# A change to a kernel

A Trainium2 kernel in raw Bass. Each change is traced through the code before it is run; then its result is given, and at the end why.

## The inputs

From the reference program:

~~~python
D_MODEL = 1024
BATCH = 1
SEQ = 512
DEPTH = 2
DEC_BATCH = 8
DEC_SEQ = 1
PAST_LEN = 2048
PAGE_SIZE = 128
N_A_LAYERS = DEPTH // 2
N_B_LAYERS = DEPTH - N_A_LAYERS
GROUP_CH = 16
N_GROUPS = D_MODEL // GROUP_CH
STATE_P = 64
DT_MIN = 0.001
DT_MAX = 0.1
N_HEADS = 16
HEAD_NOPE = 64
HEAD_ROPE = 32
HEAD_V = 64
KV_RANK = 256
Q_RANK = 384
ROPE_BASE = 10000.0
Q_BLOCK = 128
D_FF = 2816
FFN_RES = 0.5
EPS = 1e-6
NEG_BIG = -1e30
kernel_name = "yoco_s5_mla_macaron_step"
~~~

The reference program's inputs, by name, type and shape:

~~~text
x_prompt: float32 [1, 512, 1024]
x_sample: float32 [8, 1, 1024]
state_s5_re: float32 [1, 8, 64, 64]
state_s5_im: float32 [1, 8, 64, 64]
cache_ckv: float32 [160, 128, 256]
cache_kpe: float32 [160, 128, 32]
page_table: int32 [8, 16]
ffn_norm: float32 [2, 2, 1024]
ffn_w_gate: float32 [2, 2, 1024, 2816]
ffn_w_up: float32 [2, 2, 1024, 2816]
ffn_w_down: float32 [2, 2, 2816, 1024]
mix_norm: float32 [2, 1024]
s5_a_re: float32 [1, 64, 64]
s5_a_im: float32 [1, 64, 64]
s5_log_dt: float32 [1, 64]
s5_b_re: float32 [1, 64, 64, 16]
s5_b_im: float32 [1, 64, 64, 16]
s5_c_re: float32 [1, 64, 16, 64]
s5_c_im: float32 [1, 64, 16, 64]
s5_d: float32 [1, 1024]
s5_w_glu_v: float32 [1, 1024, 1024]
s5_w_glu_g: float32 [1, 1024, 1024]
mla_w_dq: float32 [1, 1024, 384]
mla_q_norm: float32 [1, 384]
mla_w_uq: float32 [1, 384, 16, 96]
mla_qn_norm: float32 [1, 64]
mla_qr_norm: float32 [1, 32]
mla_w_o: float32 [1, 1024, 1024]
kv_in_norm: float32 [1024]
kv_w_dkv: float32 [1024, 288]
kv_c_norm: float32 [256]
kv_kpe_norm: float32 [32]
kv_w_uk: float32 [256, 16, 64]
kv_w_uv: float32 [256, 16, 64]
~~~

## The kernel

This version passes the check below. Parts that the changes do not touch are left out, as marked.

~~~python
import math
from contextlib import ExitStack
import numpy as np
import concourse.bass as bass
from concourse import mybir
F32 = mybir.dt.float32
F32R = mybir.dt.float32r
I32 = mybir.dt.int32
BF16 = mybir.dt.bfloat16
ALU = mybir.AluOpType
ACT = mybir.ActivationFunctionType
AX = mybir.AxisListType
P = 128
D = 1024
KD = D // P
# ... lines 16 to 25 left out
GC = 16
NS = 64
L = 8
# ... lines 29 to 36 left out
DQ = DN + DR
# ... lines 38 to 41 left out
QT = QR // P
PAST = 2048
PAGE = 128
NPG = PAST // PAGE
NPOOL = 160
SP_PG = 9
N_SP, N_POOL = 2 * SP_PG - 1, 2 * (NPG - SP_PG) + 1
# ... lines 49 to 85 left out
def constants():
# ... lines 87 to 100 left out
    for h in range(2):
        c[:, C_PAR + h] = (q // GC) % 2 == h
# ... lines 103 to 109 left out
    c[:NG, C_GRP:C_ALL] = np.arange(NG)[:, None] == np.arange(D)[None, :] // GC
# ... lines 111 to 151 left out
class Chain:
    def __init__(self, eng, sem):
        self.eng, self.sem, self.n = eng, sem, 0
    def __call__(self, ins):
        self.n = self.n + 1
        ins.then_inc(self.sem, 1)
        self.eng.wait_ge(self.sem, self.n)
def yoco_step(nc, inp, out):
# ... lines 160 to 163 left out
    with ctx:
        def take(scope, *tensors):
            return [scope.enter_context(nc.sbuf_tensor(*t)) for t in tensors]
        def sem(name):
            return ctx.enter_context(nc.semaphore(name))
        with ExitStack() as end:
            yo, yso = take(end, ("yo", [P, 4, D], F32), ("yso", [NB, D], F32))
        with ExitStack() as s:
            ctc, = take(s, ("ctc", [P, 2, NPAIR, L, GC], F32))
# ... lines 173 to 184 left out
        with ExitStack() as s:
# ... lines 186 to 192 left out
            with ExitStack() as a:
                u, xs, sn, wba = take(
                    a, ("u", [P, KD, TOK], F32), ("xs", [P, 2, NPAIR, NBK, NB8 + 1], F32),
                    ("sn", [P, 2, NPAIR, NB], F32), ("wba", [P, 2, L, P], F32))
        with ExitStack() as s:
            kt, ct, ct0, wb2, stmp, mu = take(
                s, ("kt", [P, 2, L, P], F32), ("ct", [P, 2, L, 2, P], F32), ("ct0", [P, 2, KD, P], F32),
# ... lines 200 to 230 left out
        ps = ctx.enter_context(nc.psum_tensor("ps", [P, 8, 512], F32))
# ... lines 232 to 236 left out
        s0r = sn[:, :, :, :].rearrange("p r n b -> p (r n b)").rearrange("p (j m) -> p j m", j=4)
        c0 = cT[:, :, :].rearrange("p r t -> p (r t)")[:, 0:2 * NPAIR * GC].rearrange("p (r n c) -> p r n c", r=2, n=NPAIR)
        be1 = cst[:, C_COS:C_COS + KD * P].rearrange("p (t m) -> p t m", t=KD)
        be = (be0[:, :, :], be1)
        ktc = sq[:, :, :].rearrange("p a t -> p (a t)")[:, 0:KD * P].rearrange("p (t j c) -> p t j c", t=KD, j=L)
        kfree = kpT[:, 0:512]
        s0 = tb[:, 1, 0:2 * NPAIR * NB].rearrange("p (r n b) -> p r n b", r=2, n=NPAIR)
        mu2 = rstc[:, 0:2 * 4 * NPAIR].rearrange("p (k w n) -> p k w n", k=2, w=4)
        xsf = rbc[0:2 * NPAIR, 0:P]
        ysa, ysb = (rbc[:, P * (1 + i):P * (1 + i) + KD * NB].rearrange("p (t b) -> p t b", t=KD) for i in range(2))
        bnat = tmpc[:, 0].rearrange("p r (n c) -> p r n c", c=GC)
        lam, lam_l, fac = prm(8, 2), prm(2, 2), prm(10, 2)
        lam_r, lam_i, fac_r, fac_i = (prm(8 + i) for i in range(4))
        hfirst = (h0[:, 0:HF, :], h0[:, HF:2 * HF, :])
        def wb(k):
            return wb2[:, :, :] if k % 3 == 2 else wba[:, k % 3]
        def plane(j):
            return bp[:, :, j, :, :].rearrange("p t r s -> p r t s")
        uv = cb[2][:, :, :].rearrange("p g r -> p (g r)")[:, 0:RT * NH * DV].rearrange("p (t m) -> p t m", t=RT)
        pb = ta[:, 0, 0:KB]
        pbT = ta[:, 1, 0:NQ * P].rearrange("p (m q) -> p m q", m=NQ)
        kbT = tb[:, 0, 0:4 * P].rearrange("p (g k) -> p g k", g=4)
        of = sq[:, 0, 0:NH // 2 * NB].rearrange("p (i b) -> p i b", b=NB)
        olat = sq[:, 1, 0:RT * NB * NH].rearrange("p (r b h) -> p r b h", r=RT, b=NB)
        ident = cst[:, C_ID:C_ID + P]
        cosT, sinT = cst[:, C_COS:C_COS + TOK], cst[:, C_SIN:C_SIN + TOK]
        w_in = [sem("w_in0"), sem("w_in1")]
        w_hi, w_lo, w_used = sem("w_hi"), sem("w_lo"), sem("w_used")
        x_in = [sem(f"x_in{j}") for j in range(5)]
        c_in, g_in, p_in, g_zero, filled = sem("c_in"), sem("g_in"), sem("p_in"), sem("g_zero"), sem("filled")
        id_in, gf_in, x_free = sem("ident_in"), sem("ffn_gain_in"), sem("x_free")
        g_tr, g_rdy, x_tr, x_upd, sq_rdy, ss_done = (sem(n) for n in ("g_tr", "g_rdy", "x_tr", "x_upd", "sq_rdy", "ss_done"))
        std_rdy, rstd_rdy, rb_rdy = sem("std_rdy"), sem("rstd_rdy"), sem("rb_rdy")
        xn_rdy, xh_rdy, xl_rdy = sem("xn_rdy"), sem("xh_rdy"), sem("xl_rdy")
        f_sig, f_g, f_u, f_t, f_h, f_hi, f_lo, g_sig = (sem(n) for n in ("f_sig", "f_g", "f_u", "f_t", "f_h", "f_hi", "f_lo", "g_sig"))
        m_zero, d_o2, t_in = sem("mla_zero"), sem("dec_o_head"), sem("trig_in")
        dch, ach, gch = sem("dch"), sem("ach"), sem("gch")
        pa, pd = sem("par_act"), sem("par_dve")
        s_in, s_s0, s_tr, s_u, s_z, s_w, s_e, s_ls, s_bb, s_bp, s_ctc, s_sb = (sem("s5_" + n) for n in (
            "in", "state_in", "tr", "u", "param_sb", "prepared", "param_ps", "lam_cols", "bb", "bp", "c_powers", "copied"))
        s_wb, s_x, s_xe, s_sc, s_sn, s_tp, s_ct, s_yp, s_ysp, s_y1, s_y2 = (sem("s5_" + n) for n in (
            "wb", "x", "x_sb", "scan", "sample", "taps_used", "ct", "y_ps", "ys_ps", "y", "y_sq"))
        s_kd, s_y3, s_y4, s_q5, s_q6, s_q7, s_fp, s_fe, s_fo = (sem("s5_" + n) for n in (
            "taps_d", "y_arg", "y_sig", "ys_out", "ys_hi", "ys_lo", "fin_ps", "fin", "fin_out"))
        k_ev, k_n, k_rot, k_rdy, k_ch, k_cl, k_op, k_oe, k_out = (sem("kv_" + n) for n in (
            "copied", "norm", "rot", "rdy", "hi", "lo", "out_ps", "out_sb", "out"))
        q_c, q_p, q_ev, q_ss, q_sd, q_rs, q_rb, q_ro, q_rot, q_rdy = (sem("q_" + n) for n in (
            "down", "tile", "copied", "ss", "std", "roots", "rb", "roped", "rot", "rdy"))
        l_in, l_tr, l_ev, l_q, l_qe, l_pe, l_s, l_rdy = (sem("lat_" + n) for n in (
            "in", "tr", "ev", "q", "q_sb", "qpe", "snew", "rdy"))
# ... lines 287 to 296 stand in the diff
        SQ = {"load": 0, "ffn00": 8, "glu": 16, "ffn01": 24, "c": 32, "kp": 34, "ffn10": 35, "dq": 43, "wo": 46}
        HID = {"ffn00": 0, "ffn01": NF, "ffn10": 2 * NF, "ffn11": 3 * NF}
        NORM = {"ffn00": 1, "s5": 2, "ffn01": 3, "kv": 4, "ckv": 5, "mla": 6, "ffn11": 7}
        GEN = {"ffn00": 0, "glu": 8, "ffn01": 16, "kv": 24, "ffn10": 32, "mla": 40, "ffn11": XQ + QT}
        GAIN = {"ffn00": G_FFN[0][0], "s5": G_MIX[0], "ffn01": G_FFN[0][1], "kv": G_KV, "ffn10": G_FFN[1][0],
                "mla": G_MIX[1], "ffn11": G_FFN[1][1]}
        NEXT = {"ffn01": "kv", "ffn10": "mla"}
        XN = {"glu": 0}
        XF = {"glu": 0, "kv": KD - 1, "wo": 2 * (KD - 1)}
        LAYER = {"ffn00": (0, 0), "ffn01": (0, 1), "ffn10": (1, 0), "ffn11": (1, 1)}
        KV = at["kv"]
        DQ0, UQ0, PR0, WO0 = at["dq"], at["uq"], at["quad"], at["wo"]
        def halves(ap):
            return ap.rearrange("p (h t) -> p h t", h=2)
        def banks(b, rows=P):
            return ps[0:rows, b:b + 2, 0:HALF]
        def pieces(cuts, size=QTR):
            got = []
            for t in range(-(-TOK // size)):
                a, e = t * size, min(t * size + size, TOK)
                for n, (lo, hi) in enumerate(cuts):
                    if max(a, lo) < min(e, hi):
                        got.append((t, max(a, lo), min(e, hi), n, max(a, lo) - lo))
            return got
        HALVES, SPLIT = pieces([(0, HALF), (HALF, TOK)]), pieces([(0, SEQ), (SEQ, TOK)])
        DEC = slice(HP * (NQ - 1), P)
        ROOT_ROWS, ROOT_COLS, DEC_RB, DEC_Q = 2, NH // 4 + 1, 1, NH // 4 + 1
        root_p, root_m = (sd[:, P * j:P * j + P].rearrange("p (t h) -> p t h", t=NQ) for j in range(2))
        def q_part(i):
            g, m = i // 3, (2, 0, 1)[i % 3]
            return g, m, NH // 2 + g if m == 2 else 2 * g + m
        def query_cols(par):
            def part(first, width, at_):
                def of_(buf, as_read=False):
                    rows = buf[par][:, 0:QT * 4 * DQ].rearrange("p (k m) -> p k m", k=QT)
                    if as_read:
                        return rows.rearrange("p k (h d) -> p k h d", d=DQ)[:, :, :, first:first + width]
                    return rows[:, :, at_:at_ + 4 * width].rearrange("p k (h d) -> p k h d", d=width)
                return of_
            def rotary(b):
                def of_(buf, as_read=False):
                    rows = buf[par][:, 0:QT * 4 * DQ].rearrange("p (k m) -> p k m", k=QT)
                    if as_read:
                        return rows.rearrange("p k (a b d) -> p k a b d", a=2, b=2)[:, :, :, b, DN:DQ]
                    return rows[:, :, 4 * DN + 2 * b * DR:4 * DN + 2 * (b + 1) * DR].rearrange("p k (a d) -> p k a d", a=2)
                return of_
            return part(0, DN, 0), rotary(0), rotary(1)
# ... lines 344 to 421 left out
        def _(sp):
# ... lines 423 to 430 left out
            def ffn(name):
                b, (l, h) = at[name], LAYER[name]
                par = b % 2
                gate = inp["ffn_w_gate"][l, h].rearrange("(k p) f -> p k f", p=P)
                up = inp["ffn_w_up"][l, h].rearrange("(k p) f -> p k f", p=P)
                down = inp["ffn_w_down"][l, h].rearrange("(k p) f -> p k f", p=P)
                def stage1(f, n):
                    load(n, par, gate[:, :, bass.ds(f * P, P)], KD)
                    load(n + 1, 1 - par, up[:, :, bass.ds(f * P, P)], KD)
                if name == "ffn00":
                    load_x(0)
                    load_x(1)
                    load(0, 0, gate[:, :, 0:P], KD)
                    load_x(2)
                    load_x(3)
                    load(1, 1, up[:, :, 0:P], KD)
                    stage1(1, 2)
                    for r, nm_ in enumerate(("re", "im")):
                        sp.dma_start(bnat[:, r], inp[f"s5_b_{nm_}"][0].rearrange("(n h) p c -> (h p) n c", h=2)).then_inc(s_in, 16)
                        sp.dma_start(plane(7)[:, r], inp[f"s5_c_{nm_}"][0].rearrange("(t g) c p -> (g c) t p", g=8)).then_inc(s_in, 16)
                    for half in range(2):
                        with sp.Fori(HF * half + 2 * (half == 0), HF * (half + 1)) as f:
                            stage1(f, f * 2 + half * KD)
                        for d in range(KD):
                            n = 2 * HF * (half + 1) + half * KD + d
                            load(n, n % 2, down[:, half * HF:half * HF + HF, d * P:d * P + P], HF)
                    return
                stage1(0, b)
                with sp.Fori(1, NF) as f:
                    stage1(f, f * 2 + b)
                with sp.Fori(0, KD) as d:
                    for half in range(2):
                        load(d * 2 + (b + 2 * NF + half), (b + half) % 2, down[:, half * HF:half * HF + HF, bass.ds(d * P, P)], HF)
            ffn("ffn00")
            b = at["glu"]
            gv = inp["s5_w_glu_v"][0].rearrange("(k p) f -> p k f", p=P)
            gg = inp["s5_w_glu_g"][0].rearrange("(k p) f -> p k f", p=P)
            load(b, b % 2, gv[:, :, 0:P], KD)
            load(b + 1, (b + 1) % 2, gg[:, :, 0:P], KD)
            sp.wait_ge(w_used, at["glu"])
            for r, nm_ in enumerate(("re", "im")):
                for j in range(2):
                    sp.dma_start(s0r[:, 2 * r + j, :], inp[f"state_s5_{nm_}"][0, 4 * j:4 * j + 4].rearrange(
                        "b (n h) p -> (b n) (h p)", h=2)).then_inc(s_s0, 16)
            sp.wait_ge(s_ct, 1)
            sp.wait_ge(s_kd, 1)
# ... lines 477 to 483 stand in the diff
                load(d * 2 + b, b % 2, gv[:, :, bass.ds(d * P, P)], KD)
                load(d * 2 + (b + 1), (b + 1) % 2, gg[:, :, bass.ds(d * P, P)], KD)
            ffn("ffn01")
            dkv = inp["kv_w_dkv"].rearrange("(k p) f -> p k f", p=P)
            for j in range(RT):
                load(KV + j, (KV + j) % 2, dkv[:, :, j * P:j * P + P], KD)
            sp.wait_ge(w_lo, KV + 1)
            for j in range(4):
                sp.dma_start(raw[(KV + 2) % 2][:, 0:KD * P].rearrange("p (k r m) -> p k r m", k=KD, r=4)[:, :, j, :],
                             dkv[:, :, R:R + DR]).then_inc(w_in[(KV + 2) % 2], 16)
            ffn("ffn10")
            dq = inp["mla_w_dq"][0].rearrange("(k p) f -> p k f", p=P)
            for j in range(QT):
                load(DQ0 + j, (DQ0 + j) % 2, dq[:, :, j * P:j * P + P], KD)
            uq = inp["mla_w_uq"][0].rearrange("(k p) h d -> p k (h d)", p=P)
            for j in range(2):
                load(UQ0 + j, (UQ0 + j) % 2, uq[:, :, j * 4 * DQ:(j + 1) * 4 * DQ], QT, 4 * DQ)
            sp.wait_ge(w_used, DQ0)
            sp.dma_start(uk[:, :, :], inp["kv_w_uk"].rearrange("(t p) h d -> p t (h d)", p=P)).then_inc(l_in, 16)
            for j in range(2, NH // 4):
                load(UQ0 + j, (UQ0 + j) % 2, uq[:, :, j * 4 * DQ:(j + 1) * 4 * DQ], QT, 4 * DQ)
            ukd = inp["kv_w_uk"].rearrange("(t p) h d -> p t (h d)", p=P)
            uvd = inp["kv_w_uv"].rearrange("(t p) h d -> p t (h d)", p=P)
            def load_quad(q):
                n, par = PR0 + q, (PR0 + q) % 2
                sp.wait_ge(w_lo, n - 1)
                for o, src in ((0, ukd), (2 * RT, uvd)):
                    sp.dma_start(raw[par][:, o * P:(o + 2 * RT) * P].rearrange("p (t m) -> p t m", t=RT),
                                 src[:, :, 2 * q * P:2 * (q + 1) * P]).then_inc(w_in[par], 16)
            wo = inp["mla_w_o"][0].rearrange("(k p) f -> p k f", p=P)
            load_quad(0)
            load_quad(1)
            def nope_rows(i):
                for h in range(2):
                    sp.dma_start(qs[0:DN, 2 * (i % 2) + h, :], qq[DN * h:DN * h + DN, i, 0:SEQ]).then_inc(a_qs[i % 2], 16)
            def rope_rows(i):
                sp.wait_ge(q_rdy, i // 2 + 1)
                for h in range(2):
                    r0 = DN * h + DR * (i % 2)
                    sp.dma_start(qs[DN:DQ, 2 * (i % 2) + h, :], qq[r0:r0 + DR, NH // 2 + i // 2, 0:SEQ]).then_inc(a_qs[i % 2], 16)
            number, pages = page_loader(sp, d_in, range(SP_PG), range(SP_PG - 1))
            sp.wait_ge(q_ev, NQT)
            nope_rows(0)
            sp.wait_ge(q_ss, NQT)
            for j in range(4):
                sp.dma_start(kk[DN:DQ, j, :], kpT[DN:DQ, 0:SEQ]).then_inc(a_kp, 16)
# ... lines 530 to 561 left out
        def _(act):
# ... lines 563 to 717 left out
            def c_columns():
                act.wait_ge(s_e, 3)
                act.wait_ge(s_w, W_LAM)
                for h in range(2):
                    for r in range(2):
                        src = ps[0:NS, 4 + 2 * r:6 + 2 * r, :].rearrange("p b (n h c) -> p (b n) h c", h=2, c=GC)
# ... lines 724 to 736 left out
                for h in range(2):
                    last = run(wb(k)[:, :, h * NS:h * NS + NS], bp[:, t, :, r, :], ACT.Copy, scale=cst[:, C_PAR + h:C_PAR + h + 1])
                last.then_inc(s_wb, 1)
            def chunk_inputs(t):
                act.wait_ge(s_x, 2 * t + 2)
                x_ps = ps[:, QP * (t % 2):QP * (t % 2) + QP, 0:2 * XW].rearrange("p q (r w) -> p r q w", r=2)
                for r in range(2):
                    x_b = x_ps[:, r, :, 0:NCH].rearrange("p q (b m) -> p q m b", m=NBK)
                    run(xs[:, r, QP * t:QP * t + QP, 1:NBK, 0:NB8], x_b[:, :, 0:NBK - 1, :], ACT.Copy)
                    run(xs[:, r, QP * t:QP * t + QP, 0, 1:NB8 + 1], x_b[:, :, NBK - 1, :], ACT.Copy)
                run(xsm[:, :, QP * t:QP * t + QP, :], x_ps[:, :, :, NCH:XW], ACT.Copy).then_inc(s_xe, 1)
            weights(0, 0)
            act.wait_ge(rb_rdy, NORM["s5"])
            run(rbc[:, 0:SEQ], ps[:, 6, :], ACT.Copy)
            run(rbc[:, SEQ:TOK], ps[:, 7, 0:NB], ACT.Copy).then_inc(s_sb, 1)
            act.wait_ge(s_e, 3 + KD)
            run(ktc.rearrange("p t j c -> p (t j c)").rearrange("p (b m) -> p b m", b=2), ps[:, 0:2, :], ACT.Copy).then_inc(s_sb, 1)
            weights(0, 1)
            act.wait_ge(s_tr, 1)
            run(s0[:, :, :, :], ps[:, 5, :].rearrange("p (r b n) -> p r n b", r=2, b=NB), ACT.Copy).then_inc(s_sb, 1)
            weights(1, 0)
            for t in range(KD):
                if t + 1 < KD:
                    weights(t + 1, 1)
                if t + 2 < KD:
                    weights(t + 2, 0)
                chunk_inputs(t)
            def out_matrices(t):
                act.wait_ge(s_ct, CT_0 if t == 2 else CT[t - 1])
                act.wait_ge(s_yp, t - 1)
                for h in range(2):
                    rows = slice(NS * h, NS * h + NS)
                    for r in range(2):
                        last = run(ct[rows, t % 2, :, r, :].rearrange("p j (q h c) -> p j q h c", q=QP, h=2)[:, :, :, h, :],
                                   ctc[rows, r, QP * t:QP * t + QP, :, :].rearrange("p q j c -> p j q c"), ACT.Copy)
                last.then_inc(s_ct, 1)
            def squared(t):
                act.wait_ge(s_yp, t + 1)
                if t == 0:
                    act.wait_ge(s_sn, 1)
                if t >= 2:
                    act.wait_ge(xl_rdy, GEN["glu"] + t - 1)
                run(tb[:, t % 2, 0:SEQ], ps[:, Y_BANK[t], :], ACT.Square, scale=math.sqrt(0.044715)).then_inc(s_y2, 1)
            def sigmoid(t):
                act.wait_ge(s_y3, t + 2)
                run(tb[:, t % 2, 0:SEQ], tb[:, t % 2, 0:SEQ], ACT.Sigmoid, scale=2.0 * math.sqrt(2.0 / math.pi)).then_inc(s_y4, 1)
            def hi_out(t):
# ... lines 784 to 807 stand in the diff
            out_matrices(5)
            act.wait_ge(s_fe, 1)
            for r in range(2):
                for j in range(2):
                    act.dma_start(out[4 + r][0].rearrange("b (n h) p -> n b (h p)", h=2)[16 * j:16 * j + 16],
                                  sn[:, :, :, :].rearrange("p r n b -> p (r n b)")[:, (2 * r + j) * P:(2 * r + j + 1) * P]).then_inc(s_fo, 16)
            squared(4)
            for t in range(5, KD):
                if t == KD - 1:
                    act.wait_ge(s_q5, 1)
                    act.wait_ge(s_ct, CT[KD - 1])
                    run(xh[:, :, SEQ:TOK], ysb, ACT.Copy).then_inc(s_q6, 1)
                squared(t)
                sigmoid(t - 1)
                hi_out(t - 1)
            sigmoid(KD - 1)
            hi_out(KD - 1)
            act.wait_ge(s_fp, 2)
            run(xsf, ps[0:2 * NPAIR, 7, P:2 * P], ACT.Copy).then_inc(s_fe, 1)
            act.wait_ge(s_fe, 2)
            for r in range(2):
                act.dma_start(out[2 + r][0, 0].rearrange("(n h) p -> n (h p)", h=2), xsf[NPAIR * r:NPAIR * r + NPAIR, :]).then_inc(s_fo, 16)
            act.dma_start(cst[:, C_COS:C_ST], inp["consts"][:, C_COS:C_ST]).then_inc(t_in, 16)
            his(g0 + 1)
            his(g0 + 2)
            for d in range(KD):
                if d < KD - 1:
                    his(g0 + 2 * d + 3)
                else:
                    high_freed("ffn01", "glu")
                act.wait_ge(w_used, g0 + 2 * d + 2)
                run(halves(tb[:, d % 2, :]), banks(5), ACT.Sigmoid).then_inc(g_sig, 1)
                if d == KD - 1:
                    act.wait_ge(x_upd, UPD["glu"] + KD)
                    high("ffn01", d)
                square(SQ["glu"] + d, d % 2, x[:, d, :], (x_upd, UPD["glu"] + d + 1))
                if d < KD - 1:
                    his(g0 + 2 * d + 4)
            ffn("ffn01")
            his(KV + 1)
            std(SQ["ffn01"] + KD, D, 5)
            his(KV + 2)
            his(KV + 3)
            high_freed("ffn10", "kv")
            act.wait_ge(w_used, KV + 3)
            high("ffn10", KD - 1)
            for k in range(RT + 1):
# ... lines 855 to 1009 left out
        def _(dve):
# ... lines 1011 to 1240 left out
            def output_power(j, ta_, tb_):
# ... lines 1242 to 1245 left out
                t0, t1 = (a.rearrange("p r (n c) -> p r n c", c=GC) for a in (ta_, tb_))
                src, dst = c0 if j == 1 else ctc[:, :, :, j - 2, :], ctc[:, :, :, j - 1, :]
                re, im = (lst[:, 0, i, :].unsqueeze(2).to_broadcast([P, NPAIR, GC]) for i in range(2))
# ... lines 1249 to 1263 left out
            same = stmp[:, 0, 0:GC]
            own(V.tensor_reduce(same, cst[:, C_ST:C_ST + NS].rearrange("p (k c) -> p c k", c=GC), AX.X, ALU.add))
            dd = stmp[:, 1, 0:KD * GC].rearrange("p (t c) -> p t c", c=GC)
            own(tt(dd, same.unsqueeze(1).to_broadcast([P, KD, GC]), gain[:, G_D:G_D + KD].unsqueeze(2).to_broadcast([P, KD, GC]), ALU.mult))
            dve.wait_ge(s_sb, SB_TAPS)
            tt(ktc[:, :, 0, :], ktc[:, :, 0, :], dd, ALU.add).then_inc(s_kd, 1)
            dve.wait_ge(s_kd, 1)
# ... lines 1271 to 1570 left out
        def _(pe):
# ... lines 1572 to 1590 left out
            def turn(dst, src, rows=P):
                return nc.tensor.transpose(dst, src, ident[0:rows, 0:rows])
            def sums(tick, par_, first, bank=4, rows=P, src=sq):
                pe.wait_ge(sq_rdy, tick + 1)
                for j in range(NQ):
                    got = mm(ps[HP * j:HP * j + HP, bank, 0:QTR], ones[0:rows, 0:HP], src[0:rows, par_, j * QTR:j * QTR + QTR],
# ... lines 1597 to 1813 left out
                got.then_inc(s_e, 1)
            def keep_busy():
                mm(ps[:, 3, :], ident, x[:, 0, 0:SEQ], start=True, stop=True, skip_group_check=True)
            def tap_products(t):
                if t == 0:
                    pe.wait_ge(s_w, W_BT)
                    pe.wait_ge(s_ctc, L - 1)
                    pe.wait_ge(x_upd, UPD["ffn00"] + KD - 1)
                c = t % 4 * P
                for r in range(2):
                    for q in range(QP):
                        cols, n = slice(32 * q, 32 * q + 32), QP * t + q
                        mm(ps[cols, t // 4, c:c + GC], be[r][:, t, cols], c0[:, r, n, :],
                           start=r == 0, stop=r == 1, skip_group_check=True)
                for r in range(2):
                    for q in range(QP):
                        cols, n = slice(32 * q, 32 * q + 32), QP * t + q
                        got = mm(ps[cols, t // 4, c + GC:c + L * GC], be[r][:, t, cols],
                                 ctc[:, r, n, 0:L - 1, :].rearrange("p j c -> p (j c)"),
                                 start=r == 0, stop=r == 1, skip_group_check=True)
                got.then_inc(s_e, 1)
            ffn_first()
            pe.wait_ge(s_s0, 64)
            for j in range(4):
                got = turn(ps[:, 5, j * P:j * P + P], s0r[:, j, :])
            got.then_inc(s_tr, 1)
            keep_busy()
            for t in range(KD):
                pe.wait_ge(s_u, t + 1)
                if t == 0:
                    pe.wait_ge(s_sb, SB_TAPS)
                    pe.wait_ge(x_upd, UPD["ffn00"] + KD)
                elif t == 1:
                    pe.wait_ge(s_sb, SB_STATE)
                else:
                    pe.wait_ge(s_xe, t - 1)
                for r in range(2):
                    k = 2 * t + r
                    pe.wait_ge(s_wb, k + 1)
                    for i in range(L):
                        for q in range(QP):
                            rows = slice(32 * q, 32 * q + 32)
                            mm(ps[:, QP * (t % 2) + q, r * XW:r * XW + NCH], wb(k)[rows, L - 1 - i, :], u[rows, t, i * NCH:(i + 1) * NCH],
                               start=i == 0, stop=i == L - 1, skip_group_check=True)
                    for q in range(QP):
                        rows = slice(32 * q, 32 * q + 32)
                        got = mm(ps[:, QP * (t % 2) + q, r * XW + NCH:(r + 1) * XW], wb(k)[rows, 0, :], u[rows, t, SEQ:TOK],
# ... lines 1861 to 1867 stand in the diff
                if t == 7:
                    pe.wait_ge(xn_rdy, XN["glu"] + 4)
                for j in range(L):
                    got = mm(ps[:, Y_BANK[t], j * NCH:SEQ], kt[:, t % 2, j, :], u[:, t, 0:(L - j) * NCH], start=j == 0, stop=False, skip_group_check=True)
                got.then_inc(s_tp, 1)
            def from_states(t):
                pe.wait_ge(s_ct, CT[t])
                pe.wait_ge(s_sc, t + 1)
                for i in range(L):
                    for r in range(2):
                        for q in range(QP):
                            cols = slice(32 * q, 32 * q + 32)
                            got = mm(ps[cols, Y_BANK[t], i * NCH:i * NCH + NCH].rearrange("p (b m) -> p b m", m=NBK), ct[:, t % 2, i, r, cols],
                                     xs[:, r, QP * t + q, :, 0:NB8].rearrange("p m b -> p b m"), start=False, stop=i == L - 1 and r == 1, skip_group_check=True)
                got.then_inc(s_yp, 1)
            def sample():
                pe.wait_ge(s_xe, KD)
                pe.wait_ge(s_ct, CT_0)
                pe.wait_ge(s_sn, 1)
                for t in range(KD):
                    for r in range(2):
                        for q in range(QP):
                            cols = slice(32 * q, 32 * q + 32)
                            got = mm(ps[cols, 7, NB * t:NB * t + NB], ct0[:, r, t, cols], sn[:, r, QP * t + q, :],
                                     start=r == 0, stop=r == 1, skip_group_check=True)
                got.then_inc(s_ysp, 1)
                for r in range(2):
                    for j in range(2):
                        got = turn(ps[:, 6, (2 * r + j) * P:(2 * r + j) * P + P], sn[:, r, 16 * j:16 * j + 16, :].rearrange("p n b -> p (n b)"))
                got.then_inc(s_fp, 1)
            taps(0)
            taps(1)
            sample()
            from_states(0)
            from_states(1)
            taps(2)
            from_states(2)
            taps(3)
            from_states(3)
            for t in range(4, KD):
                taps(t)
            for t in range(4, KD):
                from_states(t)
            pe.wait_ge(s_y1, 1)
            turn(ps[0:2 * NPAIR, 7, P:2 * P], xs[:, :, :, 0, NB8].rearrange("p r n -> p (r n)")).then_inc(s_fp, 1)
            g0, U, S = at["glu"], UPD["glu"], SQ["glu"]
            for d in range(KD):
# ... lines 1915 to 2019 left out
            def values(q, part):
# ... lines 2021 to 2023 left out
                for t in range(2):
                    rows = slice((2 * part + t) * P, (2 * part + t + 1) * P)
                    for r in range(RT):
                        for m, (w, c) in enumerate(terms):
                            at_ = (RT + r) * 2 * P
                            got = mm(ps[:, bank, t * 2 * P:(t + 1) * 2 * P], c[:, r, rows], w[par_][:, at_:at_ + 2 * P],
# ... lines 2030 to 2085 left out
                        got = mm(ps[DR * h:DR * h + DR, 2 + n, t * P:t * P + P], ident[:, row:row + 1].to_broadcast([P, DR]),
                                 rstc[:, P:2 * P], start=True, stop=True, skip_group_check=True)
                got.then_inc(q_rb, 1)
            def decode_roots():
                pe.wait_ge(q_rs, 1)
                pe.wait_ge(l_ev, NH // 2)
                pe.wait_ge(q_ro, NH // 4)
                for i in range(NQT):
                    w, r0, at_ = (DN, 2 * i, 2 * NB) if i < NH // 2 else (DR, 4 * (i - NH // 2), 3 * NB)
                    for h in range(P // w):
                        row = HP * (NQ - 1) + r0 + (h if w == DN else Q_POS[h])
                        got = mm(ps[w * h:w * h + w, 6, i * NB:i * NB + NB], ident[DEC, row:row + 1].to_broadcast([HP, w]),
                                 rstd[DEC, at_:at_ + NB], start=True, stop=True, skip_group_check=True)
                got.then_inc(q_rb, 1)
            def latent_queries():
                pe.wait_ge(q_ro, DEC_Q)
                for r in range(RT):
                    for i in range(NH // 2):
                        c = (r * (NH // 2) + i) * NB
                        for h in range(2):
                            got = mm(ps[:, 6 + h, c:c + NB], ukT[DN * h:DN * h + DN, i, r, :], qq[DN * h:DN * h + DN, i, SEQ:TOK],
                                     start=True, stop=True, skip_group_check=True)
                got.then_inc(l_q, 1)
            def new_scores():
                pe.wait_ge(l_qe, 1)
                pe.wait_ge(l_pe, 1)
                for r in range(RT):
                    mm(ps[0:NB, 6, 0:NB * HP], cT[:, r, SEQ:TOK], qlat[:, r, :, :].rearrange("p b h -> p (b h)"), start=r == 0, stop=False)
                got = mm(ps[0:NB, 6, 0:NB * HP], kpT[0:DR, SEQ:TOK], qpe[0:DR, :, 0, :], start=False, stop=True)
                got.then_inc(l_s, 1)
            keys(0)
            keys(1)
            decode_roots()
            spread_roots(0)
            pe.wait_ge(q_rs, ROOT_ROWS)
            turn(ps[:, 7, 0:P], rstc[:, 0:P]).then_inc(q_rot, 1)
            spread_roots(1)
            values(0, 0)
            spread_roots(2)
            spread_roots(3)
            pe.wait_ge(q_rdy, 2)
            latent_queries()
            values(0, 1)
            new_scores()
            for n in range(NSS):
                scores(0, n)
            def turned(b, q):
# ... lines 2133 to 2139 stand in the diff
                for s in range(4):
                    if q < 8:
                        src = cb[j][:, 4 * (q % 4) + s, (q // 4) * P:(q // 4) * P + P]
                    else:
                        src = kb[j][:, 4 * s:4 * s + 4, :].rearrange("p g e -> p (g e)")
                    got = turn(ps[:, (0, 1, 7)[n % 3], s * P:s * P + P], src)
                got.then_inc(d_t, 1)
            for i in range(NH // 2):
                more = i + 1 < NH // 2
                if more:
                    scores(i + 1, 0)
                if i >= 1:
                    weighted(i - 1)
                turned_probs(i, 0)
                if more:
                    scores(i + 1, 1)
                turned_probs(i, 1)
                if i + 2 < NH // 2:
                    keys(i + 2)
                if more:
                    scores(i + 1, 2)
                turned_probs(i, 2)
                if more:
                    scores(i + 1, 3)
                turned_probs(i, 3)
                if not more:
                    turned(0, 0)
                turned_probs(i, 4)
                if not more:
                    turned(0, 1)
                turned_probs(i, 5)
                if i + 2 < NH // 2:
                    values(i // 2 + 1, i % 2)
            for q in range(2, 6):
                turned(0, q)
            weighted(NH // 2 - 1)
            for q in range(6, 9):
                turned(0, q)
            def wo_half(d, half, k0, k1):
                pe.wait_ge(w_lo, WO0 + d + 1)
                hi_, lo_ = (wh[(WO0 + d) % 2], wl[(WO0 + d) % 2]) if d < 2 else (w4h[:, d - 2], w4l[:, d - 2])
                for k in range(k0, k1):
                    for m, (w, srcs_) in enumerate(((hi_, (xh, xl)), (lo_, (xh,)))):
                        for s, src in enumerate(srcs_):
                            got = mm(ps[:, d + 4 * half, 0:HALF], w[:, k * P:k * P + P], src[:, k, half * HALF:half * HALF + HALF],
                                     start=k == 0 and m == 0 and s == 0, stop=k == KD - 1 and m == 1)
# ... lines 2186 to 2264 left out
        def _(pool):
# ... lines 2266 to 2271 left out
            rows = [(0, 32, inp["ffn_norm"].rearrange("l s (k p) -> (l s k) p", p=P)),
# ... lines 2273 to 2277 left out
            for r0, n, src in rows:
# ... lines 2279 to 2319 left out
            for r in range(2):
                for h in range(2):
                    rows = slice(NS * h, NS * h + NS)
                    last = G.tensor_copy(be[r][rows].rearrange("p t (q h c) -> p t q h c", q=QP, h=2)[:, :, :, h, :],
                                         bnat[rows, r].rearrange("p (t q) c -> p t q c", q=QP))
# ... lines 2325 to 2347 left out
                m = 2 * m
                own(last)
            for k in range(2):
                src = mu2[:, 0] if k else mu[:, NBK - 1]
                t0, t1 = (kfree[:, 256 * i:256 * i + 2 * NPAIR].rearrange("p (r n) -> p r n", r=2) for i in range(2))
                T(t0, src[:, 0:1, :].to_broadcast([P, 2, NPAIR]), src[:, 0:2, :], ALU.mult)
                own(T(t1, src[:, 1:2, :].to_broadcast([P, 2, NPAIR]), src[:, 2:4, :], ALU.mult))
                own(T(mu2[:, k, 0:2, :], t0, t1, ALU.add))
                G.tensor_scalar(mu2[:, k, 2, :], mu2[:, k, 1, :], -1.0, None, ALU.mult)
                last = G.tensor_copy(mu2[:, k, 3, :], mu2[:, k, 0, :])
                if k == 0:
                    own(last)
            last.then_inc(s_w, 1)
            pool.wait_ge(w_used, at["glu"])
            G.memset(xs[:, :, :, 0, 0:1], 0.0)
            def out_matrices(t):
                if t >= 2:
                    pool.wait_ge(s_yp, t - 1)
                for h in range(2):
                    rows = slice(NS * h, NS * h + NS)
                    for r in range(2):
                        last = G.tensor_copy(ct[rows, t % 2, :, r, :].rearrange("p j (q h c) -> p j q h c", q=QP, h=2)[:, :, :, h, :],
                                             ctc[rows, r, QP * t:QP * t + QP, :, :].rearrange("p q j c -> p j q c"))
                last.then_inc(s_ct, 1)
                pool.wait_ge(s_ct, CT[t])
            pool.wait_ge(s_wb, 4)
            G.memset(kt[:, :, :, :], 0.0).then_inc(s_ct, 1)
            pool.wait_ge(s_ctc, L)
            for t in range(2):
                pool.wait_ge(s_wb, 4 * t + 8)
                own(G.memset(ct[:, t], 0.0))
                out_matrices(t)
            pool.wait_ge(s_wb, 2 * KD)
            own(G.memset(ct0[:, :, :, :], 0.0))
            for h in range(2):
                rows = slice(NS * h, NS * h + NS)
                for r in range(2):
                    last = G.tensor_copy(ct0[rows, r, :, :].rearrange("p t (q h c) -> p (t q) h c", q=QP, h=2)[:, :, h, :], c0[rows, r, :, :])
            last.then_inc(s_ct, 1)
            pool.wait_ge(s_ct, CT_0)
            pool.wait_ge(s_xe, KD)
            pool.wait_ge(s_sb, SB_STATE)
            half = kfree[:, 0:512].rearrange("p (r n b) -> p r n b", r=2, n=NPAIR)
            for i, dst in enumerate((sn[:, :, :, :], half)):
                for r in range(2):
                    last = T(dst[:, r], lst[:, 0, 2 * i + r, :].unsqueeze(2).to_broadcast([P, NPAIR, NB]), s0[:, i, :, :], ALU.mult)
# ... lines 2394 to 2399 stand in the diff
            pool.wait_ge(k_oe, 1)
            pool.dma_start(out[6][0].rearrange("(t p) r -> p t r", p=P), cko[:, :, 0:R]).then_inc(k_out, 16)
            pool.dma_start(out[7][0].rearrange("(t p) r -> p t r", p=P), cko[:, :, R:R + DR]).then_inc(k_out, 16)
            pool.dma_start(out[8][:, 0, :], cks[:, 0:R]).then_inc(k_out, 16)
            pool.dma_start(out[9][:, 0, :], cks[:, R:R + DR]).then_inc(k_out, 16)
            pool.wait_ge(x_upd, UPD["ffn10"] + KD)
            G.memset(qlat[:, :, :, :], 0.0)
            G.memset(qpe[:, :, :, :], 0.0).then_inc(m_zero, 1)
            number, pages = page_loader(pool, d_kin, range(SP_PG, NPG), range(SP_PG - 1, NPG))
            for b in range(AHEAD):
                number(b)
            for b in range(NB):
                pages(b)
INS = ["x_prompt", "x_sample", "state_s5_re", "state_s5_im", "cache_ckv", "cache_kpe", "page_table",
       "ffn_norm", "ffn_w_gate", "ffn_w_up", "ffn_w_down", "mix_norm",
       "s5_a_re", "s5_a_im", "s5_log_dt", "s5_b_re", "s5_b_im", "s5_c_re", "s5_c_im", "s5_d", "s5_w_glu_v", "s5_w_glu_g",
       "mla_w_dq", "mla_q_norm", "mla_w_uq", "mla_qn_norm", "mla_qr_norm", "mla_w_o",
       "kv_in_norm", "kv_w_dkv", "kv_c_norm", "kv_kpe_norm", "kv_w_uk", "kv_w_uv"]
OUTS = [(1, SEQ, D), (NB, 1, D), (1, 1, NG, NS), (1, 1, NG, NS), (1, NB, NG, NS), (1, NB, NG, NS),
        (1, SEQ, R), (1, SEQ, DR), (NB, 1, R), (NB, 1, DR)]
def kernel(**inputs):
    import concourse.bacc as bacc
    from concourse.bass_utils import run_bass_kernel_spmd
    nc = bacc.Bacc("TRN2", target_bir_lowering=False, num_devices=1)
    arrays = {name: np.ascontiguousarray(inputs[name]) for name in INS}
    arrays["consts"] = constants()
    inp = {name: nc.dram_tensor(name, a.shape, mybir.dt.from_np(a.dtype), kind="ExternalInput").ap()
           for name, a in arrays.items()}
    out = [nc.dram_tensor(f"out_{i}", shape, F32, kind="ExternalOutput").ap() for i, shape in enumerate(OUTS)]
    yoco_step(nc, inp, out)
    r = run_bass_kernel_spmd(nc, [arrays], core_ids=[0])
    return tuple(r.results[0][f"out_{i}"] for i in range(len(OUTS)))
~~~

## The check

Each version is built for the chip and then run in the instruction-level simulator with its race detector on. The run must end, and the outputs must be finite and agree with the reference within bounds. A version can fail by a data race, a semaphore race, a deadlock, NaN or inf, wrong values, a read of memory that it has not written, or a refusal by the build. The simulator fills memory that was never written with NaN and refuses most reads of bytes that still belong to an earlier tile.

## Change 1, to the kernel above

~~~diff
--- before.py
+++ after.py
@@ -287,10 +287,11 @@
         a_k, a_ke, a_v, a_ve, a_mk, a_s, a_m, a_e, a_p, a_t, a_te, a_to, a_o, a_oh, a_ol, a_kp = (sem("att_" + n) for n in (
             "k", "k_sb", "v", "v_sb", "mask", "s", "max", "exp", "p", "tr", "tr_a", "tr_d", "o", "oh", "ol", "kpe"))
         a_qs = [sem("att_qs0"), sem("att_qs1")]
-        d_in, d_kin = [sem(f"dec_in{j}") for j in range(3)], [sem(f"dec_kin{j}") for j in range(3)]
+        d_in, d_kin = [sem(f"dec_in{j}") for j in range(3)], [sem(f"pool_in{j}") for j in range(3)]
         d_uv, d_pt, d_t, d_ta, d_td, d_s, d_m, d_e, d_pt2, d_pe, d_o, d_oe, d_rt, d_w, d_we, d_ws, d_wp, d_l, d_fin, d_of, d_oh, d_ol = (
             sem("dec_" + n) for n in ("uv", "pt", "tr", "tr_a", "tr_d", "s", "max", "exp", "p_tr", "p_sb", "o", "o_sb", "rows",
                                       "logw", "w", "w_norm", "w_ps", "lat_ps", "fin", "of", "oh", "ol"))
+        s_kp, KP_ALL = d_kin[0:2], 3 * 16 * (P // GC // 2)
         s_kb = [sem("s5_taps_blocks0"), sem("s5_taps_blocks1")]
         y_tr, y_sb, y_out = sem("y_tr"), sem("y_sb"), sem("y_out")
         UPD = {"load": 0, "half": 8, "ffn00": 16, "glu": 24, "ffn01": 32, "ffn10": 40, "wo": 48, "ffn11": 56}
@@ -477,7 +478,7 @@
             for t in range(KD):
                 if t >= 2:
                     sp.wait_ge(s_tp, t - 1)
-                for g in range(P // GC):
+                for g in range(P // GC if t < 2 else P // GC // 2):
                     rows = slice(GC * g, GC * g + GC)
                     sp.dma_start(kt[rows, t % 2, :, rows], ktc[rows, t, :, :]).then_inc(s_kb[t % 2], 16)
             with sp.Fori(1, KD) as d:
@@ -784,24 +785,24 @@
                 act.wait_ge(xn_rdy, XN["glu"] + t + 1)
                 act.wait_ge(s_ct, CT[min(t + 1, KD - 1)])
                 run(xh[:, t, 0:SEQ], tb[:, t % 2, 0:SEQ], ACT.Copy).then_inc(xh_rdy, 1)
+            act.wait_ge(s_fp, 1)
+            run(sn[:, :, :, :].rearrange("p r n b -> p (r n b)"), ps[:, 6, :], ACT.Copy).then_inc(s_fe, 1)
+            out_matrices(2)
             act.wait_ge(s_y1, 1)
             run(ysb, ysa, ACT.Square, scale=math.sqrt(0.044715)).then_inc(s_y2, 1)
             act.wait_ge(s_y3, 1)
             run(ysb, ysb, ACT.Sigmoid, scale=2.0 * math.sqrt(2.0 / math.pi)).then_inc(s_y4, 1)
-            act.wait_ge(s_fp, 1)
-            run(sn[:, :, :, :].rearrange("p r n b -> p (r n b)"), ps[:, 6, :], ACT.Copy).then_inc(s_fe, 1)
-            out_matrices(2)
             squared(0)
+            out_matrices(3)
             sigmoid(0)
             hi_out(0)
-            out_matrices(3)
             squared(1)
             sigmoid(1)
             hi_out(1)
+            out_matrices(4)
             squared(2)
             sigmoid(2)
             hi_out(2)
-            out_matrices(4)
             squared(3)
             sigmoid(3)
             hi_out(3)
@@ -1861,7 +1862,9 @@
                                  start=True, stop=True, skip_group_check=True)
                     got.then_inc(s_x, 1)
             def taps(t):
-                pe.wait_ge(s_kb[t % 2], (t // 2 + 1) * 16 * (P // GC))
+                pe.wait_ge(s_kb[t % 2], 16 * (P // GC) + (t // 2) * 16 * (P // GC // 2))
+                if t >= 2:
+                    pe.wait_ge(s_kp[t % 2], (t // 2) * 16 * (P // GC // 2))
                 pe.wait_ge(s_xe, KD if t >= 4 else KD - 1)
                 if t == 6:
                     pe.wait_ge(s_fe, 1)
@@ -2133,7 +2136,7 @@
                 j, n = b % 3, b * 9 + q
                 if q == 0:
                     pe.wait_ge(d_in[j], (b // 3 + 1) * 16 * N_SP)
-                    pe.wait_ge(d_kin[j], (b // 3 + 1) * 16 * N_POOL)
+                    pe.wait_ge(d_kin[j], (b // 3 + 1) * 16 * N_POOL + (KP_ALL if j < 2 else 0))
                 if n >= 3:
                     b0, q0 = divmod(n - 3, 9)
                     pe.wait_ge(d_td if q0 % 2 else d_ta, (4 if q0 % 2 else 5) * b0 + q0 // 2 + 1)
@@ -2394,6 +2397,14 @@
             own(last)
             own(T(sn[:, :, :, :], sn[:, :, :, :], half, ALU.add))
             T(sn[:, :, :, :], sn[:, :, :, :], xsm[:, :, :, :], ALU.add).then_inc(s_sn, 1)
+            pool.wait_ge(s_kd, 1)
+            def tap_blocks(t):
+                pool.wait_ge(s_tp, t - 1)
+                for g in range(P // GC // 2, P // GC):
+                    rows = slice(GC * g, GC * g + GC)
+                    pool.dma_start(kt[rows, t % 2, :, rows], ktc[rows, t, :, :]).then_inc(s_kp[t % 2], 16)
+            for t in range(2, KD):
+                tap_blocks(t)
             pool.wait_ge(s_ct, CT[5])
             for t in range(6, KD):
                 out_matrices(t)
~~~

### Trace

1. The diff in order.
 - Semaphores: the names behind `d_kin` change, `s_kp` becomes `d_kin[0:2]`, and `KP_ALL = 3*16*(P//GC//2)`.
 - SP: for t >= 2 it loads 4 diagonal blocks of `kt` instead of 8, on `s_kb[t % 2]`.
 - ACT: the `sn` copy (bank 6, `s_fe`) and `out_matrices(2)` move ahead of the `ysb` work; `out_matrices(3)` and `(4)` move earlier.
 - PE `taps`: a new total on `s_kb` and an added wait on `s_kp`.
 - PE `turned`: `KP_ALL` is added to the `d_kin` wait for j < 2.
 - Pool: `tap_blocks(2..7)` now issues DMAs for blocks 4 to 7 from `ktc` to `kt`, after the `s_sn` work.

2. Counts on `s_kb`. P//GC = 8 and half of it is 4. Slot 0 takes t=0 with 8*16 = 128, then t=2, 4, 6 with 64 each, giving 192, 256, 320. The wait is `16 * 8 + (t // 2) * 64`: t=0 128, t=2 192, t=4 256, t=6 320. Slot 1 is the same for t=1, 3, 5, 7. Each wait is the full total of all DMAs issued so far, as the Trainium skill's DMA page requires for completion.

3. Counts on `s_kp`. Slot 0 receives 4*16 = 64 for each of t=2, 4, 6, giving 64, 128, 192. The wait `(t // 2) * 64` matches. `KP_ALL` is 3*16*4 = 192, the final value of both slots. `d_kin[2]` receives none and `j < 2` excludes it.

4. Can a later generation's increments fill an earlier wait? `tap_blocks(4)` starts with `pool.wait_ge(s_tp, 3)`. `s_tp` reaches 3 at the end of `taps(2)`, whose waits for 64 on `s_kp[0]` and 192 on `s_kb[0]` have then passed. SP has the same gate, `sp.wait_ge(s_tp, t - 1)`. For t=7 both wait for `s_tp` 6, after `taps(5)`. One generation is in flight per slot, so every wait has only one way to be met.

5. Can page loads on `d_kin` mix with tap blocks? Pool issues pages after `k_oe` and `x_upd` at `UPD["ffn10"] + KD`, long after `taps(7)` consumed 192. Page batch 0 in slot 0 adds N_POOL*16 = 15*16 = 240, and `turned(0, 0)` waits for 240 + 192 = 432. For b=3 it waits for 480 + 192 = 672. For b=2 in slot 2 it waits for 240. The printed PE wait is consistent. The body of `page_loader`, and any other absolute wait on `d_kin`, stand in left-out lines; nothing printed waits on it elsewhere.

6. Is `ktc` final when Pool reads it? The DVE add of `dd` into plane 0 carries `s_kd`, and Pool waits `s_kd` 1. That add follows `dve.wait_ge(s_sb, SB_TAPS)`, which covers ACT's copy of the taps. Both writers are behind the read.

7. Is `kt` zeroed and free? Pool's own `G.memset(kt...)` increments `s_ct`, and Pool later waits `CT_0`. The counts give memset 1, ct(0) 2, ct(1) 3, ct0 4, and ACT adds only after its wait for `CT_0`, so the memset has landed. The previous user of slot t%2 is `taps(t-2)`, the (t-1)th increment of `s_tp`, exactly the number waited. SP writes rows 0 to 63 and Pool rows 64 to 127, with no common bytes. The source and target views are those the SP form used, with dim 0 alone stepping partitions; a plain copy from Pool is legal for SWDGE.

8. Can `ktc`, which lies in `sq`, be overwritten while Pool's DMAs read? The glu squares write `sq` after `x_upd` of glu. Glu products on PE come after `taps(7)`, which waited for all `s_kp` and `s_kb` increments. Completion of the reads is therefore ordered before them.

9. Could Pool's new waits close a cycle? Pool stands at `s_tp` 6 before `out_matrices(6)`. PE reaches `taps(5)` after `from_states(3)`, needing CT[3], which ACT supplies with `out_matrices(3)`. `taps(4)` and `taps(5)` precede every `from_states(4..)`, so they need no CT[6]. `tap_blocks(2)` needs `s_tp` 1, from `taps(0)`, which depends on SP blocks only. `taps(7)` needs `xn_rdy` 4, on ACT's path through `sigmoid(3)`, not Pool's ct(6). No circle stands here.

10. ACT order. `s_fp` 1 comes after `sample()`, whose inputs are `s_xe`, `CT_0` and `s_sn`, none needing the `ysb` work. `out_matrices(2)` waits `s_yp` 1, that is `from_states(0)`, needing `s_sc` 1. `out_matrices(3)` waits `s_yp` 2 before `sigmoid(0)`; `from_states(1)` follows immediately on PE. `out_matrices(4)` waits `s_yp` 3 before `squared(2)`, which waits for the same 3. A cycle would need DVE to hold a scan behind `s_y2` or `s_y4`. The DVE loop is left out; printed lines show no such link.

11. Do moved ACT accesses collide? The copy into `sn` follows the PE transposes through `s_fp`, and those follow the `ct0` products in the same matmul order. Bank 6 is read by ACT while DVE handles `ysa` from bank 7, a different bank. PE reuses bank 6 only after `s_fe` 1, in `taps(6)`. `out_matrices(4)` writes `ct[:, 0]` after `s_yp` 3, when `from_states(2)` is finished. The `ysb` steps keep their `s_y1` and `s_y3` waits.

12. Does `hi_out` destroy `ctc` early, if `xh` shares its bytes? `hi_out(t)` waits CT[min(t+1, 7)]. On ACT, ct(3) now precedes `hi_out(0)` and ct(4) precedes `hi_out(1)`, so reads move earlier relative to the overwrites. Pool's reads for 6 and 7 remain covered by `hi_out(5)` and `(6)`. The `s_ct` sequence stays 5, 6, 7, 8 from ACT, then 9, 10 from Pool, which still waits CT[5].

13. Weighing: every printed total agrees and each new write has a gate. The riskiest access is Pool's DMA into `kt[rows, t % 2]`, closed by `pool.wait_ge(s_tp, t - 1)` before it and `pe.wait_ge(s_kp[t % 2], ...)` after it. What remains is the shared `d_kin` in unprinted waits and the unprinted DVE order. The forecast is a pass.

Verdict before the run: it passes the check (chance of passing: 83 in 100).

### Result

The version passed the check. It also gave the right result on a Trainium2 chip.

## Why change 1 passed

A near version deadlocked:

~~~text
DeadlockException: Deadlock detected!
simulate(): machine quiescent with 21 timeline(s) still parked — deadlock:
  core 0 I-17457: parked on SemWait { wait: SyncWait { sync_type: semaphore, id: 165, ant_name: Some("s5_y_ps"), wait_mode: sem_ge_imm, wait_value: Some(5), wait_reg: None }, receive_overhead_ns: 35 }
  core 0 I-214: parked on SemWait { wait: SyncWait { sync_type: semaphore, id: 103, ant_name: Some("w_lo"), wait_mode: sem_ge_reg, wait_value: None, wait_reg: Some("SP_tmp_211") }, receive_overhead_ns: 0 }
[cut]
~~~

From that version to this one:

~~~diff
--- before.py
+++ after.py
@@ -2404,11 +2404,9 @@
                     rows = slice(GC * g, GC * g + GC)
                     pool.dma_start(kt[rows, t % 2, :, rows], ktc[rows, t, :, :]).then_inc(s_kp[t % 2], 16)
-            for t in range(2, 6):
+            for t in range(2, KD):
                 tap_blocks(t)
             pool.wait_ge(s_ct, CT[5])
-            out_matrices(6)
-            tap_blocks(6)
-            out_matrices(7)
-            tap_blocks(7)
+            for t in range(6, KD):
+                out_matrices(t)
             pool.wait_ge(k_oe, 1)
             pool.dma_start(out[6][0].rearrange("(t p) r -> p t r", p=P), cko[:, :, 0:R]).then_inc(k_out, 16)
~~~

The easiest break is a cycle between Pool and PE. PE runs `taps(4)` to `taps(7)` before any `from_states(4)`, so `s_yp` stays at 4 until all taps are done. In Pool, `out_matrices(6)` begins with `pool.wait_ge(s_yp, t - 1)`, that is 5, which only `from_states(4)` supplies.

`taps(6)` waits for `s_kp[0]` at 3 * 64 = 192, and the third 64 comes from `tap_blocks(6)`. The near version placed `out_matrices(6)` before `tap_blocks(6)`. Pool then waited for `s_yp` 5, PE waited for Pool's blocks, and neither could move. The message shows the wait on `s5_y_ps` with value 5. That line names no engine: it may be Pool's wait or ACT's in `squared(4)`, which also needs `s_yp` 5, and this cycle holds up both. The `w_lo` wait is likely downstream.

Here `for t in range(2, KD): tap_blocks(t)` runs wholly before `out_matrices(6)`. Its last gate is `s_tp` 6, raised by `taps(5)`, which waits on no later Pool work. The rule comes from the code: an engine must issue what its peer awaits before it waits on that peer's later result.

The data side holds too. Each slot reload waits `s_tp` t-1, and `taps(t)` waits for both engines' full counts, 16 per DMA, as the Trainium skill's DMA page requires.

The trace in hindsight. The forecast was right. Step 9 decided it: `taps(4)` and `taps(5)` precede every `from_states(4..)`, and Pool's loads precede `out_matrices(6)`. It did not spell out the `s_yp` 5 wait.

Step 8 is false in "`taps(7)`, which waited for all `s_kp` and `s_kb` increments": it waits on slot 1 only; `taps(6)` covers slot 0. Step 9 is false in "depends on SP blocks only": `taps(0)` also waits for `s_xe` at KD-1 = 7. Step 12 is false in "ct(4) precedes `hi_out(1)`": the new ACT order has `out_matrices(4)` after `hi_out(1)` and before `hi_out(2)`, which is still earlier than before the change.

Steps 10 and 11 rested on the left-out DVE code and `Y_BANK`, steps 7 and 12 on left-out `CT` values, step 12 also on an unprinted buffer overlap, and step 5 on `page_loader`. The pass in the race-checked simulator settles these doubts for that run; the chip run shows a right result only.

To carry over. When part of a load moves to another engine's queue, check that every load the consumer needs is issued before that engine waits on a result the consumer produces only after those loads; here, compare `tap_blocks(6)` and `tap_blocks(7)` with the `s_yp` wait in `out_matrices(6)`.
